# A change to a kernel

A Trainium2 kernel in Tile. Each change is traced through the code before it is run; then its result is given, and at the end why.

## The inputs

From the reference program:

~~~python
D_MODEL = 2048
BATCH = 1
SEQ = 512
DEPTH = 1
MIX_WIDTH = D_MODEL
DIFF_WIDTH = MIX_WIDTH // 2
MLA_WIDTH = MIX_WIDTH - DIFF_WIDTH
DH_DIFF = 64
DV_DIFF = 2 * DH_DIFF
H_DIFF = DIFF_WIDTH // DV_DIFF
QK_NOPE = 128
QK_ROPE = 64
QK_HEAD = QK_NOPE + QK_ROPE
V_MLA = 128
H_MLA = MLA_WIDTH // V_MLA
Q_LORA = 512
KV_LORA = 256
ROPE_THETA = 10000.0
D_FF = ((8 * D_MODEL + 3 * 256 - 1) // (3 * 256)) * 256
REL_BUCKETS = 32
REL_MAX_DIST = 128
Q_BLOCK = 128
EPS = 1e-6
Q_DIFF_COLS = H_DIFF * 2 * DH_DIFF
K_DIFF_COLS = H_DIFF * 2 * DH_DIFF
V_DIFF_COLS = H_DIFF * DV_DIFF
IN_COLS = Q_DIFF_COLS + K_DIFF_COLS + V_DIFF_COLS + Q_LORA + KV_LORA + QK_ROPE
kernel_name = "hybrid_diffattn_mla_adaln_encoder"
_drawn_inputs = setup_inputs
def setup_inputs(seed: int = 0) -> dict:
    key = jax.random.key(seed)
    ks = jax.random.split(key, 24)
    f32 = jnp.float32
    L = DEPTH
    def w(k, shape, fan_in, scale=1.0):
        return jax.random.normal(k, shape, f32) * (scale * fan_in ** -0.5)
    def gain(k, shape):
        return 1.0 + 0.02 * jax.random.normal(k, shape, f32)
    return {
        "x": jax.random.normal(ks[0], (BATCH, SEQ, D_MODEL), f32),
        "c": jax.random.normal(ks[1], (BATCH, D_MODEL), f32),
        "rel_bias": 0.5 * jax.random.normal(ks[2], (REL_BUCKETS, H_DIFF), f32),
        "w_ada": w(ks[3], (L, D_MODEL, 6 * D_MODEL), D_MODEL, 0.5),
        "b_ada": 0.1 * jax.random.normal(ks[4], (L, 6 * D_MODEL), f32),
        "g_norm1": gain(ks[5], (L, D_MODEL)),
        "w_in": w(ks[6], (L, D_MODEL, IN_COLS), D_MODEL),
        "g_q_diff": gain(ks[7], (L, DH_DIFF)),
        "g_k_diff": gain(ks[8], (L, DH_DIFF)),
        "lambda_vecs": 0.1 * jax.random.normal(ks[9], (L, 4, DH_DIFF), f32),
        "g_subln": gain(ks[10], (L, DV_DIFF)),
        "g_q_a": gain(ks[11], (L, Q_LORA)),
        "w_q_b": w(ks[12], (L, Q_LORA, H_MLA * QK_HEAD), Q_LORA),
        "g_kv_a": gain(ks[13], (L, KV_LORA)),
        "w_kv_b": w(ks[14], (L, KV_LORA, H_MLA * (QK_NOPE + V_MLA)), KV_LORA),
        "g_q_mla": gain(ks[15], (L, QK_HEAD)),
        "g_k_mla": gain(ks[16], (L, QK_HEAD)),
        "w_out": w(ks[17], (L, MIX_WIDTH, D_MODEL), MIX_WIDTH),
        "g_norm2": gain(ks[18], (L, D_MODEL)),
        "w_gate": w(ks[19], (L, D_MODEL, D_FF), D_MODEL),
        "w_up": w(ks[20], (L, D_MODEL, D_FF), D_MODEL),
        "w_down": w(ks[21], (L, D_FF, D_MODEL), D_FF),
    }
def setup_inputs(seed=0):
    import zlib
    import numpy as np
    out = dict(_drawn_inputs(seed))
    spreads = {}
    factors = {'rel_bias': 3.503,
     'g_norm1': 8.0,
     'g_q_diff': 8.0,
     'g_k_diff': 8.0,
     'lambda_vecs': 8.0,
     'g_subln': 24.239,
     'g_q_a': 8.0,
     'w_q_b': 3.462,
     'g_kv_a': 8.0,
     'g_q_mla': 8.0,
     'g_k_mla': 8.0,
     'g_norm2': 8.0}
    for name, (base, spread) in spreads.items():
        noise = np.random.default_rng([zlib.crc32(name.encode()), seed]).standard_normal(out[name].shape)
        drawn = base * np.exp(spread * noise) if base else spread * noise
        out[name] = __import__('jax').numpy.asarray(drawn.astype(out[name].dtype))
    for name, factor in factors.items():
        out[name] = (out[name] * factor).astype(out[name].dtype)
    return out
~~~

## The kernel

This version passes the check below.

~~~python
import math
from contextlib import ExitStack
import numpy as np
import concourse.bass as bass
import concourse.tile as tile
from concourse import mybir
from concourse._compat import with_exitstack
F32 = mybir.dt.float32
F32R = mybir.dt.float32r
AF = mybir.ActivationFunctionType
ALU = mybir.AluOpType
AX = mybir.AxisListType
PSUM = bass.MemoryType.PSUM
DRAM = bass.MemoryType.DRAM
P = 128
D = 2048
S = 512
NT = S // P
KC = D // P
H = 8
DFF = 5632
QL = 512
KVL = 256
ROPE = 64
NOPE = 128
QKH = 192
EPS = 1e-6
LAMBDA_INIT = 0.8 - 0.6 * math.exp(-0.3 * 0)
ORDERED = {mybir.EngineType.PE}
N_SLOTS = 45
FIRST = 4
BLOCKS = ((0, 2), (2, 2), (4, 4), (8, 4), (12, 4))
PARTS = (4, 4, 4, 4, 3, 3)
class Weights:
    def __init__(self, nc, pool, plan):
        self.nc, self.pool, self.plan = nc, pool, plan
        self.raw, self.parts, self.at = {}, {}, 0
        self.flip = 0
    def load(self, i):
        if i >= len(self.plan) or i in self.raw or i in self.parts:
            return
        _, shape, srcs, _ = self.plan[i]
        n = int(np.prod(shape))
        raw = self.pool.tile([P, 1024], F32, tag="raw", bufs=3, name="raw")
        if len(srcs.shape) == 3:
            self.nc.sync.dma_start(out=raw[:, :n].rearrange("p (k n) -> p k n", k=shape[0]), in_=srcs)
        else:
            rv = raw[:, :n].rearrange("p (k s n) -> p k s n", k=shape[0], s=3)
            for k in range(shape[0]):
                self.nc.sync.dma_start(out=rv[:, k], in_=srcs[:, k])
        self.raw[i] = raw
    def split(self, i):
        if i >= len(self.plan) or i in self.parts:
            return
        self.load(i)
        nc = self.nc
        _, shape, _, eng = self.plan[i]
        n = int(np.prod(shape))
        raw = self.raw.pop(i)
        hi = self.pool.tile([P, 1024], F32R, tag="hi", bufs=2, name="hi")
        lo = self.pool.tile([P, 1024], F32R, tag="lo", bufs=2, name="lo")
        nc.scalar.copy(out=hi[:, :n], in_=raw[:, :n])
        if eng == "alt":
            self.flip ^= 1
            eng = "dve" if self.flip else "pool"
        e = nc.vector if eng == "dve" else nc.gpsimd
        e.tensor_tensor(out=lo[:, :n], in0=raw[:, :n], in1=hi[:, :n].bitcast(F32), op=ALU.subtract)
        self.parts[i] = tuple(w[:, :n].rearrange("p (k n) -> p k n", k=shape[0]) for w in (hi, lo))
    def get(self, key):
        i = self.at
        assert self.plan[i][0] == key, (self.plan[i][0], key)
        self.at += 1
        self.split(i)
        self.load(i + 1)
        self.split(i + 1)
        self.load(i + 2)
        return self.parts.pop(i)
class Filler:
    def __init__(self, gen):
        self.gen, self.debt, self.done = gen, 0.0, False
    def run(self, us):
        self.debt += us
        while self.debt > 0 and not self.done:
            t = next(self.gen, None)
            if t is None:
                self.done = True
            elif t == 0:
                self.debt = 0
            else:
                self.debt -= t
    def until(self, cond):
        while not cond() and not self.done:
            if next(self.gen, None) is None:
                self.done = True
    def finish(self):
        self.until(lambda: False)
def weight_plan(a):
    w_in = a["w_in"][0]
    qkv = w_in[:, 0:3 * H * P].rearrange("(k p) (s n) -> p k s n", p=P, s=3)
    plan = []
    def rows(w, r0, nk, c0, n):
        return w[r0:r0 + nk * P, c0:c0 + n].rearrange("(k p) n -> p k n", p=P)
    def add_in(h, j):
        plan.append((("in", h, j), [2, 384], qkv[:, 2 * j:2 * j + 2, :, h * P:(h + 1) * P], "pool"))
    for k0, nk in BLOCKS:
        for h in range(FIRST):
            for j in range(k0 // 2, (k0 + nk) // 2):
                add_in(h, j)
    for h in range(FIRST, H):
        for j in range(KC // 2):
            add_in(h, j)
    c0 = 3 * H * P
    for i in range(2):
        for j in range(KC // 4):
            plan.append((("cq", i, j), [4, 256], rows(w_in, j * 512, 4, c0 + i * 256, 256), "pool"))
    for j in range(KC // 2):
        plan.append((("ckv", j), [2, 320], rows(w_in, j * 256, 2, c0 + QL, 320), "pool"))
    def add_out(b, j0, j1):
        for j in range(j0, j1):
            plan.append((("out", b, j), [2, 512], rows(a["w_out"][0], j * 256, 2, b * 512, 512), "alt"))
    for pr in range(4):
        for j in range(2):
            plan.append((("qb", pr, j), [2, 384], rows(a["w_q_b"][0], j * 256, 2, pr * 384, 384), "pool"))
        plan.append((("kvb", pr), [2, 512], rows(a["w_kv_b"][0], 0, 2, pr * 512, 512), "pool"))
        if pr == 1:
            add_out(2, 0, 4)
        elif pr == 3:
            add_out(3, 0, 4)
    add_out(0, 0, 8)
    add_out(1, 0, 8)
    add_out(2, 4, 8)
    add_out(3, 4, 8)
    def pair(j):
        for k4 in range(4):
            for n in ("gate", "up"):
                plan.append(((n, j, k4), [4, 256], rows(a["w_" + n][0], k4 * 512, 4, j * 256, 256), "alt"))
    j = 0
    pair(0)
    for i, n in enumerate(PARTS):
        for q in range(1, n):
            pair(j + q)
        if i + 1 < len(PARTS):
            pair(j + n)
        for b in range(4):
            for q in range(n):
                plan.append((("down", b, j + q), [2, 512], rows(a["w_down"][0], (j + q) * 256, 2, b * 512, 512),
                             "alt"))
        j += n
    return plan
@with_exitstack
def hybrid_layer(ctx, tc, a, out):
    nc = tc.nc
    act, dve, pool, pe, sp = nc.scalar, nc.vector, nc.gpsimd, nc.tensor, nc.sync
    w_ada = a["w_ada"][0].rearrange("(p q) n -> p q n", q=KC)
    b_ada = a["b_ada"]
    x = a["x"][0]
    const = ctx.enter_context(tc.tile_pool(name="const", bufs=1))
    big = ctx.enter_context(tc.tile_pool(name="big", bufs=1))
    wp = ctx.enter_context(tc.tile_pool(name="wp", bufs=1))
    psum = ctx.enter_context(tc.tile_pool(name="psum", bufs=4, space=PSUM))
    dram = ctx.enter_context(tc.tile_pool(name="dram", bufs=1, space=DRAM))
    W = Weights(nc, wp, weight_plan(a))
    def open_pool(name):
        p = tc.tile_pool(name=name, bufs=1, reuse_waits="tile")
        return p, p.__enter__()
    def close_pool(p):
        p[0].__exit__(None, None, None)
    def slot(name, dt=F32R):
        return big.tile([P, S], dt, tag="A", bufs=N_SLOTS, name=name)
    def bank(tag, name):
        return psum.tile([P, 512], F32, tag=tag, name=name)
    turn, spare = [0], ["tmp"]
    def next_tag():
        turn[0] ^= 1
        return "tmp" if turn[0] else "acc"
    def f(ap):
        return ap.bitcast(F32)
    def tsl(t):
        return slice(t * P, (t + 1) * P)
    def mm3(o, ah, al, bh, bl, start, stop):
        pe.matmul(o, ah, bh, start=start, stop=False)
        pe.matmul(o, al, bh, start=False, stop=False)
        pe.matmul(o, ah, bl, start=False, stop=stop)
    ident = const.tile([P, P], F32, name="ident")
    sp.dma_start(out=ident, in_=a["ident"])
    c_col = const.tile([P, KC], F32, name="c_col")
    sp.dma_start(out=c_col, in_=a["c"][0].rearrange("(p q) -> p q", q=KC))
    act.activation(c_col, c_col, AF.Silu)
    ones = const.tile([P, 1], F32, name="ones")
    dve.memset(ones, 1.0)
    ones_r = const.tile([P, P], F32R, name="ones_r")
    act.activation(ones_r, ident, AF.Identity, scale=0.0, bias=ones)
    mhalf = const.tile([P, 4 * NT], F32, name="mhalf")
    dve.memset(mhalf, -0.5)
    def rsqrt(dst, src, scale, eps=EPS):
        n = src.shape[-1]
        pool.tensor_scalar(out=dst, in0=src, scalar1=scale, scalar2=eps, op0=ALU.mult, op1=ALU.add)
        pool.tensor_tensor(out=dst, in0=dst, in1=mhalf[:, :n], op=ALU.pow)
    sh = open_pool("sh")
    st = open_pool("st")
    stage = st[1].tile([P, P], F32, name="stage")
    (C_G1, C_BSH1, C_BSC1, C_G2, C_BSH2, C_BSC2, C_SUB, C_GQ, C_GK, C_QM, C_KM, C_QA, C_KVA, N_SMALL) = (
        0, 16, 32, 48, 64, 80, 96, 97, 98, 99, 100, 101, 105, 107)
    small = const.tile([P, N_SMALL], F32, name="small")
    def rows(r, src, n):
        sp.dma_start(out=stage[r:r + n, :], in_=src.rearrange("(r n) -> r n", n=P))
    N_FIRST = 48
    rows(C_G1, a["g_norm1"][0], 16)
    rows(C_BSH1, b_ada[0, 0:2 * D], 32)
    def scol(c, n=1):
        return small[:, c:c + n]
    anti = const.tile([P, P], F32, name="anti")
    G1 = const.tile([P, KC], F32, name="G1")
    SH1 = const.tile([P, KC], F32, name="SH1")
    G2 = const.tile([P, KC], F32, name="G2")
    SH2 = const.tile([P, KC], F32, name="SH2")
    nlam = const.tile([P, 1], F32, name="nlam")
    vecd = dram.tile([H, 1024], F32, name="vecd")
    rowd = dram.tile([1, D], F32, name="rowd")
    def ada_sum(raws, accs, col0, width, nq, bias=None):
        acc = accs()
        if bias is not None:
            pool.memset(acc[:, :width], 0.0)
            sp.dma_start(out=acc[0:1, :width], in_=bias)
        for j in range(KC // nq):
            raw = raws()
            raw = raw[:, :nq * width].rearrange("p (q n) -> p q n", q=nq)
            sp.dma_start(out=raw, in_=w_ada[:, nq * j:nq * (j + 1), col0:col0 + width])
            for i in range(nq):
                q = nq * j + i
                if bias is None and q == 0:
                    dve.tensor_scalar(out=acc[:, :width], in0=raw[:, i, :width], scalar1=c_col[:, 0:1], scalar2=None,
                                      op0=ALU.mult)
                else:
                    dve.scalar_tensor_tensor(out=acc[:, :width], in0=raw[:, i, :width], scalar=c_col[:, q:q + 1],
                                             in1=acc[:, :width], op0=ALU.mult, op1=ALU.add)
            yield None
        yield acc
    def ada_scale_shift(raws, accs, p_scale, p_shift, k0, nk, G, SH, cg, cbs, cbh, wait, nq=None):
        ks = slice(k0, k0 + nk)
        sums = []
        for part in (p_scale, p_shift):
            acc = None
            for acc in ada_sum(raws, accs, part * D + k0 * P, nk * P, nq or 8 // nk):
                if acc is None:
                    yield None
            sums.append(acc)
        for _ in range(wait):
            yield None
        ps = bank(spare[0], "ps_ada")
        for i, acc in enumerate(sums):
            for m in range(nk):
                pe.matmul(ps[:, i * nk + m:i * nk + m + 1], acc[:, tsl(m)], ones, start=True, stop=True)
        dve.tensor_tensor(out=G[:, ks], in0=ps[:, 0:nk], in1=scol(cbs + k0, nk), op=ALU.add)
        dve.tensor_tensor(out=G[:, ks], in0=G[:, ks], in1=scol(cg + k0, nk), op=ALU.mult)
        dve.tensor_tensor(out=SH[:, ks], in0=ps[:, nk:2 * nk], in1=scol(cbh + k0, nk), op=ALU.add)
        yield None
    def ada_row(raws, accs, part, c0, width, nq, tag, emit):
        acc = None
        col0 = part * D + c0
        for acc in ada_sum(raws, accs, col0, width, nq, b_ada[0:1, col0:col0 + width]):
            if acc is None:
                yield None
        ah, al = accs(F32R), accs(F32R)
        act.copy(out=ah[:, :width], in_=acc[:, :width])
        dve.tensor_tensor(out=al[:, :width], in0=acc[:, :width], in1=f(ah)[:, :width], op=ALU.subtract)
        yield None
        ps = bank(tag or spare[0], "ps_row")
        pe.matmul(ps[:, :width], ones_r, ah[:, :width], start=True, stop=False)
        pe.matmul(ps[:, :width], ones_r, al[:, :width], start=False, stop=True)
        emit(ps[:, :width], c0, width)
        yield None
    def raws0():
        return st[1].tile([P, 1024], F32, tag="araw", bufs=5, name="araw")
    def accs0(dt=F32):
        return st[1].tile([P, 512], dt, tag="acc", bufs=4, name="adaacc")
    ssq1 = st[1].tile([P, NT, 4], F32, name="ssq1")
    rstd1 = st[1].tile([P, NT], F32, name="rstd1")
    xs = [[slot("xs", F32) for _ in range(4)] for _ in range(NT)]
    for t in range(NT):
        for b in range(4):
            sp.dma_start(out=xs[t][b], in_=x[t * P:(t + 1) * P, b * 512:(b + 1) * 512])
    ps = bank("tmp", "ps_small")
    pe.transpose(ps[:, :N_FIRST], stage[:N_FIRST, :], ident[:N_FIRST, :N_FIRST])
    dve.tensor_copy(out=small[:, :N_FIRST], in_=ps[:, :N_FIRST])
    dve.tensor_scalar(out=scol(C_BSC1, 16), in0=scol(C_BSC1, 16), scalar1=1.0, scalar2=None, op0=ALU.add)
    stage2 = st[1].tile([P, P], F32, name="stage2")
    def load_small():
        def rows(r, src, n):
            act.dma_start(out=stage2[r - N_FIRST:r - N_FIRST + n, :], in_=src.rearrange("(r n) -> r n", n=P))
        act.dma_start(out=anti, in_=a["anti"])
        rows(C_G2, a["g_norm2"][0], 16)
        rows(C_BSH2, b_ada[0, 3 * D:5 * D], 32)
        rows(C_SUB, a["g_subln"][0], 1)
        for r, g in ((C_GQ, "g_q_diff"), (C_GK, "g_k_diff")):
            act.dma_start(out=stage2[r - N_FIRST:r - N_FIRST + 1, :].rearrange("r (a b) -> r a b", a=2),
                         in_=a[g][0:1, :].unsqueeze(1).broadcast_to([1, 2, 64]))
        rows(C_QM, a["g_q_mla"][0, 0:NOPE], 1)
        rows(C_KM, a["g_k_mla"][0, 0:NOPE], 1)
        rows(C_QA, a["g_q_a"][0], 4)
        rows(C_KVA, a["g_kv_a"][0], 2)
    def use_small():
        n = N_SMALL - N_FIRST
        ps = bank(spare[0], "ps_small")
        pe.transpose(ps[:, :n], stage2[:n, :], ident[:n, :n])
        dve.tensor_copy(out=small[:, N_FIRST:], in_=ps[:, :n])
        for c, n, s1, op in ((C_BSC2, 16, 1.0, ALU.add), (C_SUB, 1, 1.0 - LAMBDA_INIT, ALU.mult),
                             (C_GQ, 1, 0.125, ALU.mult), (C_QM, 1, QKH ** -0.5, ALU.mult)):
            dve.tensor_scalar(out=scol(c, n), in0=scol(c, n), scalar1=s1, scalar2=None, op0=op)
    for t in range(NT):
        for b in range(4):
            sq = st[1].tile([P, 512], F32, tag="sq", bufs=2, name="sq1")
            act.activation(sq, xs[t][b], AF.Square, accum_out=ssq1[:, t, b:b + 1])
        dve.tensor_reduce(out=rstd1[:, t:t + 1], in_=ssq1[:, t, :], axis=AX.X, op=ALU.add)
        rsqrt(rstd1[:, t:t + 1], rstd1[:, t:t + 1], 1.0 / D)
        for b in range(4):
            dve.tensor_scalar(out=xs[t][b], in0=xs[t][b], scalar1=rstd1[:, t:t + 1], scalar2=None, op0=ALU.mult)
    xnT = []
    for kc in range(KC):
        ps = bank("tmp", "ps_x")
        for t in range(NT):
            pe.transpose(ps[:, tsl(t)], xs[t][kc // 4][:, tsl(kc % 4)], ident)
        xt = slot("xnT", F32)
        act.copy(out=xt, in_=ps)
        xnT.append(xt)
    hT = [None] * KC
    def modulation(k0, nk):
        yield from ada_scale_shift(raws0, accs0, 1, 0, k0, nk, G1, SH1, C_G1, C_BSC1, C_BSH1, 2)
        for kc in range(k0, k0 + nk):
            hh, hl = slot("hh"), slot("hl")
            xt = xnT[kc]
            dve.tensor_scalar(out=xt, in0=xt, scalar1=G1[:, kc:kc + 1], scalar2=SH1[:, kc:kc + 1],
                              op0=ALU.mult, op1=ALU.add)
            act.copy(out=hh, in_=xt)
            pool.tensor_tensor(out=hl, in0=xt, in1=f(hh), op=ALU.subtract)
            hT[kc] = (hh, hl)
            yield None
    def raw_tile(name="raw_in"):
        return sh[1].tile([P, 384], F32, tag="rin", bufs=16, name=name)
    def project(pss, lhs, width, chunks, k0=0, n=None, first=True, last=True, fine=False):
        n = len(lhs) if n is None else n
        kc = k0
        for key in chunks:
            wh, wl = W.get(key)
            nk = wh.shape[1]
            def mm(t, i):
                hh, hl = lhs[kc + i]
                mm3(pss[t][:, :width], hh[:, tsl(t)], hl[:, tsl(t)], wh[:, i], wl[:, i],
                    first and kc + i == k0, last and kc + i == k0 + n - 1)
            if kc + nk < k0 + n:
                for i in range(nk):
                    for t in range(NT):
                        mm(t, i)
                        if fine:
                            yield 3 * width * 0.000424
                    if not fine:
                        yield 12 * width * 0.000424
            else:
                for t in range(NT):
                    for i in range(nk):
                        mm(t, i)
                    if t % 2 or fine:
                        yield (1 if fine else 2) * 3 * nk * width * 0.000424
            kc += nk
    raw_in = {}
    def head_block(h, k0, nk, tag):
        pss = [bank(tag, "ps_in") for _ in range(NT)]
        yield from project(pss, hT, 384, [("in", h, j) for j in range(k0 // 2, (k0 + nk) // 2)], k0, nk)
        if k0 == 0:
            raw_in[h] = [raw_tile() for _ in range(NT)]
        for t in range(NT):
            if k0 == 0:
                act.copy(out=raw_in[h][t], in_=pss[t][:, :384])
            elif t % 2 and k0 + nk < KC:
                tm = st[1].tile([P, 512], F32, tag="sq", bufs=2, name="tm")[:, :384]
                act.copy(out=tm, in_=pss[t][:, :384])
                pool.tensor_tensor(out=raw_in[h][t], in0=raw_in[h][t], in1=tm, op=ALU.add)
            else:
                dve.tensor_tensor(out=raw_in[h][t], in0=raw_in[h][t], in1=pss[t][:, :384], op=ALU.add)
    def block(key, chunks, width):
        pss = [bank("acc", "ps_in") for _ in range(NT)]
        yield from project(pss, hT, width, chunks)
        while len(raw_in) >= FIRST:
            yield 0
        r = [raw_tile() for _ in range(NT)]
        for t in range(NT):
            act.copy(out=r[t][:, :width], in_=pss[t][:, :width])
        raw_in[key] = r
    for _ in modulation(*BLOCKS[0]):
        pass
    for i, (k0, nk) in enumerate(BLOCKS):
        final = i + 1 == len(BLOCKS)
        side = iter(()) if final else modulation(*BLOCKS[i + 1])
        steps = (16 + 4 + (0 if final else BLOCKS[i + 1][1])) / (FIRST * nk * 0.85)
        due = 0.0
        for h in range(1 if final else FIRST):
            tag = next_tag()
            spare[0] = "tmp" if tag == "acc" else "acc"
            for _ in head_block(h, k0, nk, tag):
                due += steps
                while due >= 1:
                    next(side, None)
                    due -= 1
        for _ in side:
            pass
        if i == 1:
            load_small()
        if i == 2:
            use_small()
    close_pool(st)
    wk = open_pool("wk")
    def t2(name):
        return wk[1].tile([P, S], F32R, tag="T2", bufs=n_t2, name=name)
    def p2(name):
        return wk[1].tile([P, S], F32, tag="P", bufs=n_p, name=name)
    def sm(n, tag, bufs=4):
        return const.tile([P, n], F32, tag=tag, bufs=bufs, name=tag)
    def at2(name):
        return wk[1].tile([P, S], F32R, tag=name, bufs=2, name=name)
    def dup_tile(name):
        return sh[1].tile([P, 2, 2, 64], F32, tag="dup", bufs=8, name=name)
    def split_v(src, own=False):
        vv = (wk if own else sh)[1].tile([P, 2, P], F32R, tag="v", bufs=2 if own else 8, name="v")
        act.copy(out=vv[:, 0, :], in_=src)
        dve.tensor_tensor(out=vv[:, 1, :], in0=src, in1=f(vv)[:, 0, :], op=ALU.subtract)
        return vv
    def split_t(ps, hi, lo, gain=None, r=slice(0, P)):
        if gain is None:
            act.copy(out=hi, in_=ps)
            dve.tensor_tensor(out=lo, in0=ps[r], in1=f(hi)[r], op=ALU.subtract)
        else:
            act.activation(hi, ps, AF.Copy, scale=small[:, gain:gain + 1])
            dve.scalar_tensor_tensor(out=lo, in0=ps[r], scalar=small[r, gain:gain + 1], in1=f(hi)[r],
                                     op0=ALU.mult, op1=ALU.subtract)
        return hi, lo
    def stacked(srcs, kind, new, gain=None, perm=None):
        ps = bank("tmp", "ps_" + kind)
        for t in range(NT):
            pe.transpose(ps[:, tsl(t)], srcs[t].rearrange("p a b -> p (a b)"), ident if perm is None else perm)
        hi = new(kind + "2")
        if kind == "q":
            return split_t(ps, hi, hi[64:128, :], gain, slice(64, 128))
        return split_t(ps, hi, new("kl")[0:64, :], gain, slice(0, 64))
    n_t2, n_p, n_sq = 6, 6, 384
    lv = slot("lv", F32)[:, :256].rearrange("p (a b) -> p a b", a=4)
    sp.dma_start(out=lv, in_=a["lambda_vecs"].broadcast_to([P, 4, 64]))
    le = sm(2, "le", 1)
    lp = slot("lp", F32)[:, :128].rearrange("p (a b) -> p a b", a=2)
    dve.tensor_tensor(out=lp, in0=lv[:, 0:4:2, :], in1=lv[:, 1:4:2, :], op=ALU.mult)
    dve.tensor_reduce(out=le, in_=lp, axis=AX.X, op=ALU.add)
    act.activation(le, le, AF.Exp)
    dve.tensor_tensor(out=nlam, in0=le[:, 1:2], in1=le[:, 0:1], op=ALU.subtract)
    dve.tensor_scalar(out=nlam, in0=nlam, scalar1=-LAMBDA_INIT, scalar2=None, op0=ALU.add)
    rb = slot("rb", F32)[0:32, :H]
    sp.dma_start(out=rb, in_=a["rel_bias"])
    for i in range(2):
        oh = slot("oh", F32)
        sp.dma_start(out=oh[0:32, :], in_=a["onehot"][:, i * 512:(i + 1) * 512])
        ps = bank("tmp", "ps_vec")
        pe.matmul(ps[0:H, :], rb, oh[0:32, :], start=True, stop=True)
        vec = slot("vec", F32)
        dve.tensor_copy(out=vec[0:H, :], in_=ps[0:H, :])
        sp.dma_start(out=vecd[:, i * 512:(i + 1) * 512], in_=vec[0:H, :])
    cs = slot("cs", F32)[:, :256].rearrange("p (t s n) -> p t s n", t=NT, s=2)
    sp.dma_start(out=cs, in_=a["rope"].rearrange("(t p) (s n) -> p t s n", p=P, s=2))
    tabs = []
    for i, g in enumerate(("g_q_mla", "g_k_mla")):
        gr = slot("gr", F32)[:, :64].rearrange("p (s n) -> p s n", s=2)
        sp.dma_start(out=gr, in_=a[g][0:1, NOPE:].rearrange("o (s n) -> o s n", s=2).broadcast_to([P, 2, 32]))
        if i == 0:
            pool.tensor_scalar(out=gr, in0=gr, scalar1=QKH ** -0.5, scalar2=None, op0=ALU.mult)
        tc_, ts_ = [sh[1].tile([P, NT, 2, 32], F32, tag="tab", bufs=4, name="tab") for _ in range(2)]
        for h2 in range(2):
            pool.tensor_tensor(out=tc_[:, :, h2, :], in0=cs[:, :, 0, :],
                               in1=gr[:, h2, :].unsqueeze(1).broadcast_to([P, NT, 32]), op=ALU.mult)
            pool.tensor_tensor(out=ts_[:, :, h2, :], in0=cs[:, :, 1, :],
                               in1=gr[:, 1 - h2, :].unsqueeze(1).broadcast_to([P, NT, 32]), op=ALU.mult)
        pool.tensor_scalar(out=ts_[:, :, 0, :], in0=ts_[:, :, 0, :], scalar1=-1.0, scalar2=None, op0=ALU.mult)
        tabs.append((tc_, ts_))
    mixT = [None] * KC
    def diff_norm(h):
        raw = raw_in.pop(h)
        ssq = sm(NT * 4, "ssq", 2)
        rs = sm(NT * 4, "rs", 2)
        for t in range(NT):
            sq = wk[1].tile([P, n_sq], F32, tag="sq", bufs=2, name="sq")[:, :256]
            act.activation(sq, raw[t][:, 0:256], AF.Square)
            dve.tensor_reduce(out=ssq[:, 4 * t:4 * t + 4], in_=sq.rearrange("p (a b) -> p a b", a=4), axis=AX.X,
                              op=ALU.add)
        rsqrt(rs, ssq, 1.0 / 64)
        qd, kd, v = [], [], []
        for t in range(NT):
            for which, dst in ((0, qd), (1, kd)):
                d = dup_tile("qd")
                src = raw[t][:, which * P:(which + 1) * P].rearrange("p (a b) -> p a b", a=2)
                r = rs[:, 4 * t + 2 * which:4 * t + 2 * which + 2]
                pool.tensor_tensor(out=d, in0=src.unsqueeze(2).broadcast_to([P, 2, 2, 64]),
                                   in1=r.unsqueeze(2).unsqueeze(3).broadcast_to([P, 2, 2, 64]), op=ALU.mult)
                dst.append(d)
            v.append(split_v(raw[t][:, 256:384]))
        return qd, kd, v
    strips = {}
    def load_strip(h):
        strip = wk[1].tile([P, 896], F32, tag="strip", bufs=1, name="strip")
        sp.dma_start(out=strip, in_=bass.AP(vecd.tensor, vecd.offset + h * 1024, [[1, P], [1, 896]]))
        return strip
    def diff_attention(h, qd, kd, v, after):
        strip = load_strip(h) if h == 0 else strips.pop(h)
        Q, K = [], []
        for c in range(2):
            Q.append(stacked([q[:, c] for q in qd], "q", t2, C_GQ, anti)[0])
            K.append(stacked([k[:, c] for k in kd], "k", t2, C_GK))
            yield
        st4, zT = {}, []
        def scores(qt):
            Pm = []
            stt = sm(4, "st")
            for c in range(2):
                ps = bank("tmp", "ps_s")
                pe.matmul(ps, Q[c][:, tsl(qt)], K[c][0], start=True, stop=False)
                pe.matmul(ps, Q[c][0:64, tsl(qt)], K[c][1], start=False, stop=True)
                pm = p2("pm")
                o = 384 - 128 * qt
                dve.tensor_tensor_reduce(out=pm, in0=ps, in1=strip[:, o:o + 512], scale=-1.0, scalar=3.0e38,
                                         op0=ALU.add, op1=ALU.min, accum_out=stt[:, c:c + 1])
                act.activation(pm, pm, AF.Exp, scale=-1.0, bias=stt[:, c:c + 1], accum_out=stt[:, 2 + c:3 + c])
                Pm.append(pm)
            cf = sm(2, "cf")
            dve.reciprocal(out=cf[:, 0:1], in_=stt[:, 3:4])
            dve.scalar_tensor_tensor(out=cf[:, 0:1], in0=cf[:, 0:1], scalar=stt[:, 2:3], in1=nlam,
                                     op0=ALU.mult, op1=ALU.mult)
            dve.scalar_tensor_tensor(out=cf[:, 1:2], in0=stt[:, 2:3], scalar=EPS, in1=stt[:, 2:3],
                                     op0=ALU.mult, op1=ALU.mult)
            dve.scalar_tensor_tensor(out=Pm[0], in0=Pm[1], scalar=cf[:, 0:1], in1=Pm[0],
                                     op0=ALU.mult, op1=ALU.add)
            st4[qt] = [Pm[0], cf]
        def trans(qt):
            ps = bank("tmp", "ps_aT")
            for kt in range(NT):
                pe.transpose(ps[:, tsl(kt)], st4[qt][0][:, tsl(kt)], ident)
            st4[qt] += split_t(ps, at2("aTh"), at2("aTl"))
        def values(qt):
            _, cf, ah, al = st4.pop(qt)
            pz = bank("tmp", "ps_z")
            for kt in range(NT):
                pe.matmul(pz[:, 0:256], ah[:, tsl(kt)], v[kt].rearrange("p a b -> p (a b)"), start=(kt == 0),
                          stop=False)
            for kt in range(NT):
                pe.matmul(pz[:, 0:128], al[:, tsl(kt)], v[kt][:, 0, :], start=False, stop=(kt == NT - 1))
            zb = wk[1].tile([P, P], F32, tag="zb", bufs=1, name="zb")
            act.copy(out=zb, in_=pz[:, 128:256])
            z = wk[1].tile([P, P], F32, tag="z", bufs=4, name="z")
            dve.tensor_tensor(out=z, in0=pz[:, 0:128], in1=zb, op=ALU.add)
            zs = sm(2, "zs")
            act.activation(zb, z, AF.Square, accum_out=zs[:, 0:1])
            pool.tensor_scalar(out=zs[:, 0:1], in0=zs[:, 0:1], scalar1=1.0 / P, scalar2=None, op0=ALU.mult)
            pool.tensor_tensor(out=zs[:, 0:1], in0=zs[:, 0:1], in1=cf[:, 1:2], op=ALU.add)
            pool.tensor_tensor(out=zs[:, 1:2], in0=zs[:, 0:1], in1=mhalf[:, 0:1], op=ALU.pow)
            pool.tensor_tensor(out=z, in0=z, in1=zs[:, 1:2].broadcast_to([P, P]), op=ALU.mult)
            zT.append(z)
        yield
        scores(0)
        yield
        scores(1)
        yield
        after()
        for qt in range(NT):
            trans(qt)
            if qt + 2 < NT:
                scores(qt + 2)
                if qt + 3 == NT and h + 1 < H:
                    strips[h + 1] = load_strip(h + 1)
            yield
            values(qt)
        yield
        yield
        def last():
            ps = bank("tmp", "ps_zT")
            for qt in range(NT):
                pe.transpose(ps[:, tsl(qt)], zT[qt], anti)
            mixT[h] = split_t(ps, slot("mh"), slot("ml"), C_SUB)
        tails.append(last)
    tails = []
    epsq = const.tile([P, NT], F32, name="epsq")
    sskpe = const.tile([P, NT], F32, name="sskpe")
    kpe = sh[1].tile([P, NT, 64], F32, name="kpe")
    latT = {}
    def rope(dst, src, tb, t, nh):
        tmp = sh[1].tile([P, 2, 2, 32], F32, tag="rt", bufs=1, name="rt")
        s4 = src.rearrange("p h (s n) -> p h s n", s=2)
        o4 = dst.rearrange("p h (s n) -> p h s n", s=2)
        for i in range(2):
            pool.tensor_tensor(out=tmp[:, :nh, i, :], in0=s4[:, :, 1 - i, :],
                               in1=tb[1][:, t, i, :].unsqueeze(1).broadcast_to([P, nh, 32]), op=ALU.mult)
        pool.tensor_tensor(out=o4, in0=s4, in1=tb[0][:, t].unsqueeze(1).broadcast_to([P, nh, 2, 32]), op=ALU.mult)
        pool.tensor_tensor(out=o4, in0=o4, in1=tmp[:, :nh], op=ALU.add)
    def latents():
        cqa, cqb, ckv = raw_in.pop("cq0"), raw_in.pop("cq1"), raw_in.pop("ckv")
        def ssq(src, dst):
            sq = wk[1].tile([P, n_sq], F32, tag="sq", bufs=2, name="sq")[:, :256]
            act.activation(sq[:, :src.shape[-1]], src, AF.Square, accum_out=dst)
        def columns(name, src, gains):
            for k in range(2):
                ps = bank("acc", "ps_l")
                for t in range(NT):
                    pe.transpose(ps[:, tsl(t)], src[t][:, tsl(k)], ident)
                latT[name].append(split_t(ps, slot(name + "h"), slot(name + "l"), gains + k))
                yield 0.44
        rkv = sm(NT, "rkv", 1)
        part = sm(NT, "cqpart", 1)
        for t in range(NT):
            ssq(ckv[t][:, :KVL], rkv[:, t:t + 1])
        rsqrt(rkv, rkv, 1.0 / KVL)
        for t in range(NT):
            pool.tensor_tensor(out=ckv[t][:, :KVL], in0=ckv[t][:, :KVL], in1=rkv[:, t:t + 1].broadcast_to([P, KVL]),
                               op=ALU.mult)
        latT["cq"], latT["ckv"] = [], []
        yield from columns("cq", cqa, C_QA)
        yield from columns("cq", cqb, C_QA + 2)
        yield from columns("ckv", ckv, C_KVA)
        for t in range(NT):
            ssq(cqa[t][:, :256], epsq[:, t:t + 1])
            ssq(cqb[t][:, :256], part[:, t:t + 1])
            ssq(ckv[t][:, KVL:KVL + ROPE], sskpe[:, t:t + 1])
            rope(kpe[:, t:t + 1, :], ckv[t][:, KVL:KVL + ROPE].unsqueeze(1), tabs[1], t, 1)
        pool.tensor_tensor(out=epsq, in0=epsq, in1=part, op=ALU.add)
        pool.tensor_scalar(out=epsq, in0=epsq, scalar1=EPS / QL, scalar2=EPS * EPS, op0=ALU.mult, op1=ALU.add)
    pairs = {}
    def mla_project(pr):
        pss = [bank("acc", "ps_in") for _ in range(NT)]
        yield from project(pss, latT["cq"], 384, [("qb", pr, 0), ("qb", pr, 1)], fine=True)
        qn, qp = [], []
        rs = sm(2 * NT, "rsq", 3)
        for t in range(NT):
            q = raw_tile("qm")
            dve.tensor_copy(out=q, in_=pss[t][:, :384])
            q = q.rearrange("p (h n) -> p h n", h=2)
            qn.append(q)
            d = dup_tile("qpe")
            rope(d[:, :, 0, :], q[:, :, NOPE:], tabs[0], t, 2)
            pool.tensor_copy(out=d[:, :, 1, :], in_=d[:, :, 0, :])
            qp.append(d)
        for t in range(NT):
            sq = wk[1].tile([P, n_sq], F32, tag="sq", bufs=2, name="sqm").rearrange("p (a b) -> p a b", a=2)
            act.activation(sq, qn[t], AF.Square)
            dve.tensor_reduce(out=rs[:, 2 * t:2 * t + 2], in_=sq, axis=AX.X, op=ALU.add)
        rs2 = rs.rearrange("p (t h) -> p t h", t=NT)
        pool.tensor_scalar(out=rs, in0=rs, scalar1=1.0 / QKH, scalar2=None, op0=ALU.mult)
        pool.tensor_tensor(out=rs2, in0=rs2, in1=epsq.unsqueeze(2).broadcast_to([P, NT, 2]), op=ALU.add)
        pool.tensor_tensor(out=rs, in0=rs, in1=mhalf[:, :2 * NT], op=ALU.pow)
        pss = [bank("acc", "ps_in") for _ in range(NT)]
        yield from project(pss, latT["ckv"], 512, [("kvb", pr)], fine=True)
        kn, kp, v = [], [], []
        rk = sm(2 * NT, "rsk", 2)
        for t in range(NT):
            pv = pss[t].rearrange("p (h s n) -> p h s n", h=2, s=2)
            sq = wk[1].tile([P, n_sq], F32, tag="sq", bufs=2, name="sqm")[:, :256].rearrange("p (a b) -> p a b", a=2)
            act.activation(sq, pv[:, :, 0, :], AF.Square)
            dve.tensor_reduce(out=rk[:, 2 * t:2 * t + 2], in_=sq, axis=AX.X, op=ALU.add)
            vr = sh[1].tile([P, 2, P], F32, tag="v", bufs=8, name="vr")
            act.copy(out=vr, in_=pv[:, :, 1, :])
            v.append(vr)
            k = raw_tile("kn")[:, :256].rearrange("p (h n) -> p h n", h=2)
            dve.tensor_copy(out=k, in_=pv[:, :, 0, :])
            kn.append(k)
        rk2 = rk.rearrange("p (t h) -> p t h", t=NT)
        pool.tensor_tensor(out=rk2, in0=rk2, in1=sskpe.unsqueeze(2).broadcast_to([P, NT, 2]), op=ALU.add)
        rsqrt(rk, rk, 1.0 / QKH)
        for t in range(NT):
            r = rk[:, 2 * t:2 * t + 2].unsqueeze(2)
            pool.tensor_tensor(out=kn[t], in0=kn[t], in1=r.broadcast_to([P, 2, P]), op=ALU.mult)
            d = dup_tile("kpt")
            pool.tensor_tensor(out=d, in0=kpe[:, t:t + 1, :].unsqueeze(1).broadcast_to([P, 2, 2, 64]),
                               in1=r.unsqueeze(3).broadcast_to([P, 2, 2, 64]), op=ALU.mult)
            kp.append(d)
        pairs[pr] = (qn, qp, kn, kp, v, rs)
    class MlaHead:
        def __init__(self, g):
            self.g, self.hh = g, g % 2
            self.qn, self.qp, self.kn, self.kp, self.v, self.rs = pairs[g // 2]
            self.P, self.vs, self.aT = [], [], []
        def operands(self, i):
            hh = self.hh
            if i < 2:
                srcs, gain, name = ((self.qn, C_QM, "qT"), (self.kn, C_KM, "kT"))[i]
                ps = bank("tmp", "ps_" + name)
                for t in range(NT):
                    pe.transpose(ps[:, tsl(t)], srcs[t][:, hh, :NOPE], ident)
                r = split_t(ps, t2(name + "h"), t2(name + "l"), gain)
                if i == 0:
                    self.qT = r
                else:
                    self.kT = r
            elif i == 2:
                self.qr, _ = stacked([q[:, hh] for q in self.qp], "q", slot)
            else:
                self.kr = stacked([k[:, hh] for k in self.kp], "k", slot)
        def scores(self, qt):
            qs = tsl(qt)
            ps = bank("tmp", "ps_s")
            mm3(ps, self.qT[0][:, qs], self.qT[1][:, qs], *self.kT, True, False)
            pe.matmul(ps, self.qr[:, qs], self.kr[0], start=False, stop=False)
            pe.matmul(ps, self.qr[0:64, qs], self.kr[1], start=False, stop=True)
            stt = sm(4, "st")
            dve.tensor_reduce(out=stt[:, 0:1], in_=ps, axis=AX.X, op=ALU.max, negate=True)
            pm = p2("pm")
            r = self.rs[:, 2 * qt + self.hh:2 * qt + self.hh + 1]
            dve.tensor_tensor(out=stt[:, 0:1], in0=stt[:, 0:1], in1=r, op=ALU.mult)
            act.activation(pm, ps, AF.Exp, scale=r, bias=stt[:, 0:1], accum_out=stt[:, 1:2])
            dve.reciprocal(out=stt[:, 2:3], in_=stt[:, 1:2])
            dve.tensor_scalar(out=pm, in0=pm, scalar1=stt[:, 2:3], scalar2=None, op0=ALU.mult)
            self.P.append(pm)
        def trans(self, kt):
            ps = bank("tmp", "ps_aT")
            for qt in range(NT):
                pe.transpose(ps[:, tsl(qt)], self.P[qt][:, tsl(kt)], ident)
            self.aT.append(split_t(ps, at2("aTh"), at2("aTl")))
            self.vs.append(split_v(self.v[kt][:, self.hh, :], True))
        def values(self, kt):
            if kt == 0:
                self.pz = bank("tmp", "ps_z")
            v = self.vs.pop(0)
            mm3(self.pz, v[:, 0, :], v[:, 1, :], *self.aT.pop(0), kt == 0, kt == NT - 1)
            if kt == NT - 1:
                mixT[H + self.g] = split_t(self.pz, slot("mh"), slot("ml"))
    def fill_diff():
        for h in range(1, FIRST):
            yield from head_block(h, *BLOCKS[-1], "acc")
            ready.add(h)
        for h in range(FIRST, H):
            yield from block(h, [("in", h, j) for j in range(KC // 2)], 384)
            ready.add(h)
        for i in range(2):
            yield from block(f"cq{i}", [("cq", i, j) for j in range(KC // 4)], 256)
        yield from block("ckv", [("ckv", j) for j in range(KC // 2)], KVL + ROPE)
        yield from latents()
        yield from mla_project(0)
    ready = {0}
    fill = Filler(fill_diff())
    def slot_of(dt=F32):
        return slot("ada", dt)
    def gate1():
        def emit(ps, c0, width):
            row = slot_of()
            dve.tensor_copy(out=row[0:1, :width], in_=ps[0:1, :])
            sp.dma_start(out=rowd[0:1, c0:c0 + width], in_=row[0:1, :width])
        for c0 in range(0, D, 512):
            yield from ada_row(slot_of, slot_of, 2, c0, 512, 1, "tmp", emit)
    g1 = gate1()
    cur = diff_norm(0)
    nxt = []
    for h in range(H):
        def after():
            if h + 1 < H:
                fill.until(lambda: h + 1 in ready)
                nxt.append(diff_norm(h + 1))
        for i, _ in enumerate(diff_attention(h, *cur, after)):
            fill.run(DIFF_FILL)
            for _ in range(2):
                next(g1, None)
            if i == 1 and len(tails) > 0:
                tails.pop(0)()
        if nxt:
            cur = nxt.pop()
    fill.finish()
    for _ in g1:
        pass
    while tails:
        tails.pop(0)()
    close_pool(wk)
    wk = open_pool("wkm")
    n_t2, n_p, n_sq = 8, 6, 384
    def out_half(b):
        pss = [bank("acc", "ps_o") for _ in range(NT)]
        yield from project(pss, mixT, 512, [("out", b, j) for j in range(4)], 0, H, last=(b > 1), fine=True)
        if b > 1:
            half[b] = [slot("half", F32) for _ in range(NT)]
            for t in range(NT):
                act.copy(out=half[b][t], in_=pss[t])
        else:
            half[b] = pss
    def fill_mla():
        for pr in range(1, 4):
            yield from mla_project(pr)
            if pr != 2:
                yield from out_half({1: 2, 3: 3}[pr])
            while pr not in started:
                yield 0
        yield from out_half(0)
    def second_modulation(raws, accs, k0, k1, nq):
        for k in range(k0, k1, 4):
            yield from ada_scale_shift(raws, accs, 4, 3, k, 4, G2, SH2, C_G2, C_BSC2, C_BSH2, 6, nq)
            G2_done[0] = k // 4 + 1
    half = {}
    G2_done = [0]
    spare[0] = "tmp"
    mod2 = second_modulation(slot_of, slot_of, 0, MOD_EARLY, 1)
    started = set()
    fill = Filler(fill_mla())
    heads = [MlaHead(0)]
    for i in range(4):
        heads[0].operands(i)
    for g in range(H + 1):
        cur = heads[g] if g < H else None
        prev = heads[g - 1] if g > 0 else None
        if g % 2 == 0:
            started.add(g // 2)
            fill.debt = 0.0
        for step in STEPS.split():
            kind, i = step[0], int(step[1:] or 0)
            if kind == "F":
                if g < H:
                    fill.run(MLA_FILL[g] / STEPS.count("F"))
                    next(mod2, None)
                    if i:
                        next(mod2, None)
            elif kind == "o":
                if g < H - 1:
                    if i == 0:
                        fill.until(lambda: (g + 1) // 2 in pairs)
                        heads.append(MlaHead(g + 1))
                    heads[g + 1].operands(i)
            elif kind == "s":
                if cur:
                    cur.scores(i)
            elif prev:
                (prev.trans if kind == "t" else prev.values)(i)
    fill.finish()
    close_pool(wk)
    close_pool(sh)
    fp = ctx.enter_context(tc.tile_pool(name="fp", bufs=1, reuse_waits="tile"))
    x1 = [[fp.tile([P, 512], F32, tag="x1", bufs=16, name="x1") for _ in range(4)] for _ in range(NT)]
    gt2 = fp.tile([P, D], F32, name="gt2")
    ssq2 = fp.tile([P, NT, 4], F32, name="ssq2")
    rstd2 = fp.tile([P, NT], F32, name="rstd2")
    rB = fp.tile([P, S], F32, name="rB")
    x1T = [None] * KC
    def tmp(name):
        return fp.tile([P, S], F32, tag="tmp", bufs=4, name=name)
    def raws2():
        return fp.tile([P, 1024], F32, tag="araw", bufs=3, name="araw")
    def accs2(dt=F32):
        return fp.tile([P, 512], dt, tag="adaacc", bufs=3, name="adaacc")
    wo = open_pool("wo")
    gt1 = wo[1].tile([P, D], F32, name="gt1")
    def residual(pss, b, t, gt):
        cs = slice(b * 512, (b + 1) * 512)
        tm = tmp("tm")
        dve.tensor_tensor(out=tm, in0=pss[t], in1=gt[:, cs], op=ALU.mult)
        dve.tensor_tensor(out=x1[t][b], in0=x1[t][b], in1=tm, op=ALU.add)
    def transposes(b, tag):
        pss = [bank(tag, "ps_xT") for _ in range(4)]
        for t in range(NT):
            for k in range(4):
                pe.transpose(pss[k][:, tsl(t)], x1[t][b][:, tsl(k)], ident)
        for k in range(4):
            s = slot("x1T", F32)
            act.copy(out=s, in_=pss[k])
            x1T[b * 4 + k] = s
    for _ in mod2:
        pass
    mod2 = second_modulation(raws2, accs2, MOD_EARLY, KC, 2)
    turn[0] = 1
    due = 0.0
    for b in range(4):
        tag = next_tag()
        spare[0] = "tmp" if tag == "acc" else "acc"
        if b == 0:
            assert tag == "acc"
            pss = half[0]
        else:
            pss = [bank(tag, "ps_o") for _ in range(NT)]
        j0 = 0 if b == 1 else 4
        for i, _ in enumerate(project(pss, mixT, 512, [("out", b, j) for j in range(j0, 8)], 2 * j0, KC - 2 * j0,
                                      first=(b > 0))):
            if b == 0 and i == 1:
                sp.dma_start(out=gt1, in_=rowd[0:1, :].broadcast_to([P, D]))
            if b == 0 and i < 8:
                for t in range(2 * (i % 2), 2 * (i % 2) + 2):
                    sp.dma_start(out=x1[t][i // 2], in_=x[t * P:(t + 1) * P, i // 2 * 512:(i // 2 + 1) * 512])
            if b == 1 and i % 2 and i < 16:
                b2, t = 2 + i // 8, i % 8 // 2
                pool.tensor_tensor(out=half[b2][t], in0=half[b2][t], in1=gt1[:, b2 * 512:(b2 + 1) * 512], op=ALU.mult)
                pool.tensor_tensor(out=x1[t][b2], in0=x1[t][b2], in1=half[b2][t], op=ALU.add)
            due += MOD_PACE[b]
            while due >= 1:
                due -= 1
                next(mod2, None)
            if i == 2 and b > 0:
                transposes(b - 1, spare[0])
        for t in range(NT):
            residual(pss, b, t, gt1)
            sq = tmp("sq")
            act.activation(sq, x1[t][b], AF.Square, accum_out=ssq2[:, t, b:b + 1])
            if b == 3:
                dve.tensor_reduce(out=rstd2[:, t:t + 1], in_=ssq2[:, t, :], axis=AX.X, op=ALU.add)
                rsqrt(rstd2[:, t:t + 1], rstd2[:, t:t + 1], 1.0 / D)
    while G2_done[0] < 3:
        next(mod2)
    transposes(3, tag)
    ps = bank(spare[0], "ps_r")
    for t in range(NT):
        pe.matmul(ps[:, tsl(t)], rstd2[:, t:t + 1].broadcast_to([P, P]), ident, start=True, stop=True)
        act.copy(out=rB[:, tsl(t)], in_=ps[:, tsl(t)])
    h2T = [None] * KC
    def second_norm(k0):
        while G2_done[0] <= k0 // 4:
            next(mod2)
        for kc in range(k0, k0 + 4):
            xt = x1T[kc]
            dve.scalar_tensor_tensor(out=xt, in0=xt, scalar=G2[:, kc:kc + 1], in1=rB, op0=ALU.mult, op1=ALU.mult)
            hh, hl = slot("h2h"), slot("h2l")
            act.activation(hh, xt, AF.Identity, bias=SH2[:, kc:kc + 1])
            dve.scalar_tensor_tensor(out=hl, in0=xt, scalar=SH2[:, kc:kc + 1], in1=f(hh), op0=ALU.add,
                                     op1=ALU.subtract)
            h2T[kc] = (hh, hl)
    second_norm(0)
    close_pool(wo)
    ax = ctx.enter_context(tc.tile_pool(name="ax", bufs=1, reuse_waits="tile"))
    def gate2():
        def emit(ps, c0, width):
            dve.tensor_copy(out=gt2[:, c0:c0 + width], in_=ps)
        for c0 in range(0, D, 512):
            yield from ada_row(raws2, accs2, 5, c0, 512, 2, None, emit)
    def gate_up(j, extra, side=iter(())):
        tag = next_tag()
        spare[0] = "tmp" if tag == "acc" else "acc"
        pg = [bank(tag, "ps_g") for _ in range(2)]
        pu = [bank(tag, "ps_u") for _ in range(2)]
        for k4 in range(4):
            for n, pp in (("gate", pg), ("up", pu)):
                wh, wl = W.get((n, j, k4))
                if n == "gate" and j == 0 and k4 < 3:
                    second_norm(4 * k4 + 4)
                for i in range(4):
                    kc = k4 * 4 + i
                    hh, hl = h2T[kc]
                    for m in range(2):
                        mm3(pp[m], wh[:, i, tsl(m)], wl[:, i, tsl(m)], hh, hl, kc == 0, kc == KC - 1)
                    if i % 2 and G2_done[0] < 4:
                        next(mod2, None)
                if G2_done[0] == 4:
                    next(side, None)
        r = []
        for m in range(2):
            sg = tmp("sg")
            act.activation(sg, pg[m], AF.Silu)
            dve.tensor_tensor(out=sg, in0=sg, in1=pu[m], op=ALU.mult)
            if extra:
                ah, al = [ax.tile([P, S], F32R, tag="ax", bufs=8, name="ax") for _ in range(2)]
            else:
                ah, al = slot("ah"), slot("al")
            act.copy(out=ah, in_=sg)
            dve.tensor_tensor(out=al, in0=sg, in1=f(ah), op=ALU.subtract)
            r.append((ah, al))
        return r
    def down(j0, acts, last):
        for b in range(4):
            tag = next_tag()
            pss = [bank(tag, "ps_d") for _ in range(NT)]
            for _ in project(pss, acts, 512, [("down", b, j0 + q) for q in range(len(acts) // 2)]):
                pass
            for t in range(NT):
                residual(pss, b, t, gt2)
                if last:
                    sp.dma_start(out=out[0, t * P:(t + 1) * P, b * 512:(b + 1) * 512], in_=x1[t][b])
    side = gate2()
    j = 0
    pend = gate_up(0, True, side)
    for i, n in enumerate(PARTS):
        acts = pend
        for q in range(1, n):
            acts = acts + gate_up(j + q, False, side)
        for _ in side:
            pass
        if i + 1 < len(PARTS):
            pend = gate_up(j + n, True)
        down(j, acts, i + 1 == len(PARTS))
        j += n
DIFF_FILL = 2.8
MOD_EARLY = 8
MOD_PACE = (0.5, 1.2, 1.2, 1.2)
STEPS = "s0 F t0 F1 t1 s1 v0 F t2 F1 v1 t3 s2 F v2 F1 o0 v3 o1 F o2 o3 s3 F1"
MLA_FILL = (16, 18, 16, 0, 16, 18, 12, 12)
_INS = ["x", "c", "rel_bias", "w_ada", "b_ada", "g_norm1", "w_in", "g_q_diff", "g_k_diff", "lambda_vecs", "g_subln",
        "g_q_a", "w_q_b", "g_kv_a", "w_kv_b", "g_q_mla", "g_k_mla", "w_out", "g_norm2", "w_gate", "w_up", "w_down"]
def _constants():
    rel = np.arange(1024) - 511
    n = np.abs(rel)
    bucket = np.zeros(1024, np.int64)
    for i, first in enumerate((1, 2, 3, 4, 5, 6, 7, 8, 12, 16, 23, 32, 46, 64, 91)):
        bucket[n >= first] = i + 1
    bucket[rel > 0] += 16
    onehot = (np.arange(32)[:, None] == bucket[None, :]).astype(np.float32)
    inv = np.float32(1.0) / np.float32(10000.0) ** (np.arange(0, ROPE, 2, dtype=np.float32) / np.float32(ROPE))
    inv[[5, 27]] = np.nextafter(inv[[5, 27]], np.float32(0))
    ang = (np.arange(S, dtype=np.float32)[:, None] * inv[None, :]).astype(np.float64)
    rope = np.concatenate([np.cos(ang), np.sin(ang)], axis=1).astype(np.float32)
    return {"ident": np.eye(P, dtype=np.float32), "anti": np.eye(P, dtype=np.float32)[::-1].copy(), "onehot": onehot, "rope": rope}
def kernel(**inputs):
    import concourse.bacc as _bacc
    from concourse.bass_utils import run_bass_kernel_spmd as _run
    nc = _bacc.Bacc("TRN2", target_bir_lowering=False, num_devices=1)
    arrays, aps = {}, {}
    given = {n: np.ascontiguousarray(inputs[n]) for n in _INS}
    given.update(_constants())
    for name, v in given.items():
        arrays[f"in_{name}_dram"] = v
        aps[name] = nc.dram_tensor(f"in_{name}_dram", v.shape, mybir.dt.from_np(v.dtype), kind="ExternalInput").ap()
    out = nc.dram_tensor("out_0_dram", (1, S, D), F32, kind="ExternalOutput").ap()
    with tile.TileContext(nc) as tc:
        with tc.manual_schedule(engines=ORDERED):
            hybrid_layer(tc, aps, out)
    r = _run(nc, [arrays], core_ids=[0])
    return r.results[0]["out_0_dram"]
~~~

## The check

Each version is built for the chip and then run in the instruction-level simulator with its race detector on. The run must end, and the outputs must be finite and agree with the reference within bounds. A version can fail by a data race, a semaphore race, a deadlock, NaN or inf, wrong values, a read of memory that it has not written, or a refusal by the build. The simulator fills memory that was never written with NaN and refuses most reads of bytes that still belong to an earlier tile. Tile gives a tile its slot at its first write; tiles of one tag take their slots in the order in which the code first writes them, while other ready work may be reordered; a deadlock over slots is found when the kernel is built.

## Change 1, to the kernel above

~~~diff
--- before.py
+++ after.py
@@ -833,7 +833,6 @@
     gt2 = fp.tile([P, D], F32, name="gt2")
     ssq2 = fp.tile([P, NT, 4], F32, name="ssq2")
     rstd2 = fp.tile([P, NT], F32, name="rstd2")
-    rB = fp.tile([P, S], F32, name="rB")
     x1T = [None] * KC
     def tmp(name):
         return fp.tile([P, S], F32, tag="tmp", bufs=4, name=name)
@@ -897,11 +896,11 @@
                 rsqrt(rstd2[:, t:t + 1], rstd2[:, t:t + 1], 1.0 / D)
     while G2_done[0] < 3:
         next(mod2)
-    transposes(3, tag)
-    ps = bank(spare[0], "ps_r")
+    transposes(3, spare[0])
+    ps = bank(tag, "ps_r")
     for t in range(NT):
         pe.matmul(ps[:, tsl(t)], rstd2[:, t:t + 1].broadcast_to([P, P]), ident, start=True, stop=True)
-        act.copy(out=rB[:, tsl(t)], in_=ps[:, tsl(t)])
+    rB = ps
     h2T = [None] * KC
     def second_norm(k0):
         while G2_done[0] <= k0 // 4:
~~~

### Trace

1. The diff, in order.
 - Hunk 1 drops `rB = fp.tile([P, S], F32, name="rB")`, one 2048-byte-per-partition SBUF tile of pool `fp`.
 - Hunk 2a changes `transposes(3, tag)` to `transposes(3, spare[0])`, moving four PSUM banks to the other tag.
 - Hunk 2b changes `ps = bank(spare[0], "ps_r")` to `bank(tag, "ps_r")`.
 - Hunk 2c removes the `act.copy` line of the loop and sets `rB = ps`, so `second_norm` reads the PSUM bank itself.

2. Tags by hand. `turn[0] = 1` before the loop, so `next_tag()` gives b=0 "acc", b=1 "tmp", b=2 "acc", b=3 "tmp". After the loop `tag` is "tmp" and `spare[0]` is "acc". The transposes of b=3 therefore take four "acc" banks and `ps_r` takes one "tmp" bank. In `gate_up(0)`, turn goes 1 to 0: `pg` and `pu` take four "acc" banks and `spare[0]` becomes "tmp".

3. Can `transposes(3, "acc")` get its banks? The last four earlier "acc" tiles are those of `transposes(2, "acc")`, issued at i == 2 of b=3, whose readers are the `act.copy` into `x1T`. All of these readers precede in code and need nothing later. The SBUF slots for `x1T[12..15]` come from tag "A": 32 for `mixT` plus 16 exceeds 45, but the `mixT` reads of b=3 are earlier on PE. They drain without needing the new transposes.

4. Can `ps_r` get its bank? The four "tmp" banks held `ps_o` of b=3. They are released by `residual(pss, b, t, gt1)`, and `rstd2` depends on those same residuals. No cycle arises.

5. How long does the bank stay held? The readers of `rB` are `second_norm(0)`, then 4, 8 and 12, called in `gate_up(0)` at k4 = 0, 1, 2. The last needs `G2_done` = 4, hence a `ps_ada` for k=12, allocated from `spare[0]`. Does that wait on `rB`? If allocated inside `gate_up(0)`, the tag is "tmp": one of four banks is `rB`, and three remain. At most the `ps_ada` and an early `ps_row` of `gate2` come in before `second_norm(12)`, since a `ps_row` needs eight weight chunks first. Three suffice, so `G2[:, 12:16]` can be formed and the last read finishes.

6. Had `rB` sat in "acc", `gate_up(0)` would need four "acc" banks while its k4 = 3 matmuls wait on `second_norm(12)`. That would be a cycle. Here all four `pg`/`pu` banks are "acc", released by the x1T copies, and `rB` is outside that tag. `gate_up(1)` does take four "tmp" banks, but after every `second_norm` call; its last bank waits only for DVE reads already written in the code.

7. Are all bytes of `rB` written? t = 0..3 write columns 0-127, 128-255, 256-383 and 384-511, giving 512 fp32 values, exactly one 2 KiB bank. Each has `start=True`. The Trainium skill's PSUM page says such a matmul clears bits and not data, so a later one leaves the earlier columns' values intact. Nothing accumulates there afterwards.

8. Is the new operand legal? `dve.scalar_tensor_tensor(out=xt, in0=xt, scalar=G2[:, kc:kc + 1], in1=rB, ...)` has `xt` and `G2` in SBUF and one tensor from PSUM. The PSUM page allows VectorE one PSUM tensor input at any dtype for reads; this is fp32, [128, 512] against [128, 512]. No GpSimd instruction touches `rB`.

9. Could a PE write hit the bank while DVE reads it? Tile tracks the reads of `ps_r`, and two live tiles do not share a bank. The gate and up matmuls land in "acc" banks, `ps_ada` in another "tmp" bank. The four PE writes to `ps_r` precede the first read by data dependency over the whole tile.

10. Values: the removed copy moved fp32 to fp32, so the factor is unchanged. `rB` is never rebound, since later banks are bound to local names in helpers. SBUF use falls by 2 KiB.

11. Forecast: the riskiest access is the long-held read of `rB` up to `second_norm(12)`. It is closed by the tag swap, which puts `ps_r` in "tmp" while `pg = [bank(tag, "ps_g") ...]` of j=0 lies in "acc", with three "tmp" banks left for `ps_ada` and `ps_row`. No fault was found, and a pass is expected.

Verdict before the run: it passes the check (chance of passing: 92 in 100).

### Result

The version passed the check.

## Why change 1 passed

A near version deadlocked:

~~~text
DeadlockException: Deadlock detected!
Tile adaacc_10470 (needed by I-10472, InstTensorCopy from kernel.py::265) is waiting for a slot of tag 'adaacc' (without tag= or offset=, a tile's tag is its name) of pool 'fp' (bufs=3); all of that tag's slots are held by adaacc_10157, adaacc_9450, adaacc_9627.
Tile araw_10661 (needed by I-10662, InstDMACopy from kernel.py::228) is waiting for a slot of tag 'araw' (without tag= or offset=, a tile's tag is its name) of pool 'fp' (bufs=3); all of that tag's slots are held by araw_10541, araw_10575, araw_10609.
[cut]
~~~

From that version to this one:

~~~diff
--- before.py
+++ after.py
@@ -897,6 +897,6 @@
     while G2_done[0] < 3:
         next(mod2)
-    transposes(3, tag)
-    ps = bank(spare[0], "ps_r")
+    transposes(3, spare[0])
+    ps = bank(tag, "ps_r")
     for t in range(NT):
         pe.matmul(ps[:, tsl(t)], rstd2[:, t:t + 1].broadcast_to([P, P]), ident, start=True, stop=True)
@@ -979,5 +979,5 @@
 DIFF_FILL = 2.8
 MOD_EARLY = 8
-MOD_PACE = (0.8, 1.3, 1.3, 0.3)
+MOD_PACE = (0.5, 1.2, 1.2, 1.2)
 STEPS = "s0 F t0 F1 t1 s1 v0 F t2 F1 v1 t3 s2 F v2 F1 o0 v3 o1 F o2 o3 s3 F1"
 MLA_FILL = (16, 18, 16, 0, 16, 18, 12, 12)
~~~

`ps_r` is held until `second_norm(12)`, the last reader of `rB`. That call needs `G2[:, 12:16]`, hence the k=12 `ps_ada` matmuls on PE. After b=3, `tag` is "tmp", so `ps = bank(tag, "ps_r")` leaves all four "acc" banks to `pg` and `pu` of `gate_up(0)`, and `ps_ada` takes another "tmp" bank.

The near version put `ps_r` in "acc". Then `pg[0]`, `pg[1]` and `pu[0]` fill the tag, and `pu[1]` waits for the last read of `rB`. PE is in `ORDERED`, so the k=12 `ps_ada` matmuls, written after the first `pu[1]` matmul, cannot pass it: a cycle. The pacing does not remove this. The passing version makes 42 `mod2` calls in the loop, and the 46th writes `ps_ada`, in the first "up" chunk at i=3, after `pu[1]` opened at i=0.

The printed part of the message does not name the PSUM pair. Likely two of its three held `adaacc` tiles are the k=12 sums awaiting those matmuls and the third is the `gate2` accumulator; the blocked `InstTensorCopy` is likely the copy into `ah`, with `araw` stuck behind. The deciding rule, a slot freed only after its last reader while PE keeps code order, comes from the code and the stated slot rules.

On a chip. No chip run of this version is shown, and a pass in the simulator leaves that open.

The trace in hindsight. The forecast was right. Steps 2 and 5 decided it: the tag alternation and the need of `second_norm(12)` for `ps_ada`. Step 6, "its k4 = 3 matmuls wait on `second_norm(12)`. That would be a cycle", is false as the closing link: `second_norm(12)` needs no k4 = 3 matmul. The cycle closes through `pu[1]` opening at k4 = 0, ahead of `ps_ada` on PE. Step 5, "a `ps_row` needs eight weight chunks first", holds for the eight `w_ada` loads of `ada_sum` but is short as a count of `gate_up` chunks: nine `side` calls precede it and the tenth writes it. Only two such calls come before `second_norm(12)`, so no `ps_row` is among its predecessors. The result settles the doubt about holding the bank through `gate_up(0)`.

To carry over. When a PSUM bank replaces an SBUF copy and so lives longer, list the banks of its tag opened before its last reader, and check whether that reader needs work queued on the ordered PE behind one of those openings.
